# A change to a kernel

A Trainium2 kernel in Tile for eight cores. Each change is traced through the code before it is run; then its result is given, and at the end why.

## The inputs

From the reference program:

~~~python
D_MODEL = 2048
BATCH = 1
SEQ = 256
DEPTH = 1
SG_GROUPS = 8
SG_GROUP_DIM = 128
SG_WIDTH = SG_GROUPS * SG_GROUP_DIM
SG_CHUNK = 128
N_HEADS = 8
N_KV_HEADS = 2
HEAD_DIM = 128
Q_PER_KV = N_HEADS // N_KV_HEADS
Q_WIDTH = N_HEADS * HEAD_DIM
KV_WIDTH = N_KV_HEADS * HEAD_DIM
WINDOW = 128
BLOCK = 128
ROPE_THETA = 500000.0
ROT_DIM = HEAD_DIM // 4
N_BRANCHES = 2
D_FF = 5632
CONV_WIDTH = 3
EPS = 1e-6
MASK_VALUE = -1e30
IN_WIDTH = 2 * SG_WIDTH + Q_WIDTH + 2 * KV_WIDTH + N_BRANCHES * D_MODEL
kernel_name = "hybrid_sgmlp_swa_sink_convffn_block"
_drawn_inputs = setup_float32
def setup_float32(seed: int = 0) -> dict:
    key = jax.random.key(0)
    ks = jax.random.split(key, 20)
    f32 = jnp.float32
    def nrm(k, shape, scale):
        return jax.random.normal(k, shape, f32) * scale
    def gain(k, n):
        return 1.0 + 0.05 * jax.random.normal(k, (DEPTH, n), f32)
    return {
        "x": nrm(ks[0], (BATCH, SEQ, D_MODEL), 1.0),
        "norm_mix_pre": gain(ks[1], D_MODEL),
        "w_in": nrm(ks[2], (DEPTH, D_MODEL, IN_WIDTH), D_MODEL ** -0.5),
        "sg_ln_g": gain(ks[3], SG_WIDTH),
        "sg_ln_b": nrm(ks[4], (DEPTH, SG_WIDTH), 0.02),
        "sg_w": nrm(ks[5], (DEPTH, SG_GROUPS, SG_CHUNK, SG_CHUNK), SG_CHUNK ** -0.5),
        "sg_b": 1.0 + nrm(ks[6], (DEPTH, SG_GROUPS, SG_CHUNK), 0.05),
        "attn_sink": nrm(ks[7], (DEPTH, N_HEADS), 1.0),
        "w_branch_a": nrm(ks[8], (DEPTH, SG_WIDTH, D_MODEL), SG_WIDTH ** -0.5),
        "w_branch_b": nrm(ks[9], (DEPTH, Q_WIDTH, D_MODEL), Q_WIDTH ** -0.5),
        "w_out": nrm(ks[10], (DEPTH, D_MODEL, D_MODEL), D_MODEL ** -0.5),
        "norm_mix_post": gain(ks[11], D_MODEL),
        "norm_ffn_pre": gain(ks[12], D_MODEL),
        "w_up": nrm(ks[13], (DEPTH, D_MODEL, 2 * D_FF), D_MODEL ** -0.5),
        "conv_w": nrm(ks[14], (DEPTH, CONV_WIDTH, 2 * D_FF), CONV_WIDTH ** -0.5),
        "conv_b": nrm(ks[15], (DEPTH, 2 * D_FF), 0.01),
        "w_down": nrm(ks[16], (DEPTH, D_FF, D_MODEL), D_FF ** -0.5),
        "norm_ffn_post": gain(ks[17], D_MODEL),
    }
def setup_float32(seed=0):
    import zlib
    import numpy as np
    out = dict(_drawn_inputs(seed))
    spreads = {}
    factors = {'sg_ln_b': 5.192, 'attn_sink': 42.656, 'conv_b': 6.996}
    for name, (base, spread) in spreads.items():
        noise = np.random.default_rng([zlib.crc32(name.encode()), seed]).standard_normal(out[name].shape)
        drawn = base * np.exp(spread * noise) if base else spread * noise
        out[name] = __import__('jax').numpy.asarray(drawn.astype(out[name].dtype))
    for name, factor in factors.items():
        out[name] = (out[name] * factor).astype(out[name].dtype)
    return out
def setup_inputs():
    return {k: jnp.asarray(v).astype(jnp.bfloat16) for k, v in setup_float32(0).items()}
~~~

## The kernel

This version passes the check below.

~~~python
import numpy as np
from concourse import mybir
import concourse.bass as bass
from concourse.replica_groups import get_cc_xor_peer_info
ALL = ("core_a", "core_b", "hbm")
BF = mybir.dt.bfloat16
F32 = mybir.dt.float32
AF = mybir.ActivationFunctionType
OP = mybir.AluOpType
AX = mybir.AxisListType
ET = mybir.EngineType
P = 128
D = 2048
KD = 16
FF = 5632
FC = 704
EPS = 1e-6
SC = float(128 ** -0.5)
def input_shard_spec():
    return {
        "sg_ln_g": (None, ALL),
        "sg_ln_b": (None, ALL),
        "sg_w": (None, ALL, None, None),
        "sg_b": (None, ALL, None),
        "attn_sink": (None, ALL),
        "w_branch_a": (None, None, ALL),
        "w_branch_b": (None, None, ALL),
        "w_out": (None, None, ALL),
        "norm_mix_post": (None, ALL),
        "w_down": (None, None, ALL),
        "norm_ffn_post": (None, ALL),
    }
def _tables():
    pos = np.arange(256, dtype=np.float32)
    inv = np.float32(500000.0) ** (-np.arange(0, 32, 2, dtype=np.float32) / np.float32(32))
    ang = pos[:, None] * inv[None, :].astype(np.float32)
    cos, sin = np.cos(ang), np.sin(ang)
    base = np.concatenate([cos[:128], sin[:128], cos[128:], sin[128:]], 1)
    rope = np.zeros((8, 128, 66), np.float32)
    for c in range(8):
        rope[c, :, 0:64] = base
        rope[c, :, 64] = c in (0, 2)
        rope[c, :, 65] = c not in (0, 2)
    return rope
def kernel(tc, ins, outs):
    nc = tc.nc
    rope_d = nc.inline_tensor(_tables(), name="const_rope")
    with (
        tc.sbuf_pool(name="sb", bufs=1) as sb,
        tc.psum_pool(name="ps", bufs=1) as psp,
        nc.allow_non_contiguous_dma(reason="column slices"),
        tc.manual_schedule(engines={ET.PE, ET.DVE, ET.Activation, ET.Pool, ET.SP}),
    ):
        _emit(tc, nc, sb, psp, ins, outs, rope_d)
def _emit(tc, nc, sb, psp, ins, outs, rope_d):
    V, A, G, T, S = nc.vector, nc.scalar, nc.gpsimd, nc.tensor, nc.sync
    ds = bass.ds
    def st(shape, dt, name, tag=None):
        return sb.tile(shape, dt, name=name, tag=tag or name)
    PA = [psp.tile([P, 512], F32, name=f"PA{i}") for i in range(4)]
    PB = [psp.tile([P, 512], F32, name=f"PB{i}") for i in range(4)]
    x_r = ins["x"][0].rearrange("(t p) d -> p t d", p=P)
    xt = st([P, 2, D], BF, "xt")
    va = st([32, P], BF, "va")
    lngr = st([1, 2, P], BF, "lngr")
    cb = st([P, 384], BF, "cb")
    ident, mask0, mask1 = cb[:, 0:128], cb[:, 128:256], cb[:, 256:384]
    G.memset(cb[:], 0.0)
    G.affine_select(out=ident, in_=ident, compare_op=OP.not_equal, fill=1.0, base=0, pattern=[[-1, P]], channel_multiplier=1)
    for q in range(4):
        S.dma_start(out=xt[:, :, q * 512:q * 512 + 512], in_=x_r[:, :, q * 512:q * 512 + 512])
    A.dma_start(out=va[0:16, :], in_=ins["norm_mix_pre"][0].rearrange("(r c) -> r c", c=P))
    A.dma_start(out=va[16:32, :], in_=ins["norm_ffn_pre"][0].rearrange("(r c) -> r c", c=P))
    ps_ = S.partition_id()
    pg = G.partition_id()
    pv = V.partition_id()
    warm = st([1, 2], F32, "warm")
    V.memset(warm[:], 0.0)
    A.activation(warm[:], warm[:], AF.Gelu_apprx_tanh)
    onesb = st([P, P], BF, "onesb")
    V.memset(onesb[:], 1.0)
    onesf = st([P, P], F32, "onesf")
    V.memset(onesf[:], 1.0)
    mhalf = st([P, 2], F32, "mhalf")
    V.memset(mhalf[:], -0.5)
    cD = st([P, 2], BF, "cD")
    V.memset(cD[:, 0:1], 1.0 / D)
    V.memset(cD[:, 1:2], 2.0 / D)
    recent = []
    def load(out, in_, depth=3, after=None):
        b = S.dma_start(out=out, in_=in_)
        if after is not None:
            tc.add_manual_dep(b.ins, after.ins.name, mybir.DependencyInfo(mybir.DependencyClass.Sync, mybir.DependencyReason.DATA), reason="load after")
        if len(recent) >= depth:
            tc.add_manual_dep(b.ins, recent[-depth].ins.name, mybir.DependencyInfo(mybir.DependencyClass.Sync, mybir.DependencyReason.DATA), reason="load depth")
        recent.append(b)
    wkv = st([P, KD, 64], BF, "wkv")
    w1 = st([P, KD, 256], BF, "w1")
    wq = st([P, KD, P], BF, "wq")
    lng = st([P, 2, P], BF, "lng")
    sgw = st([P, P], BF, "sgw")
    wg = [st([P, KD, 256], BF, f"wg{b}") for b in range(2)]
    wbr = [st([P, 8, 256], BF, f"wbr{b}") for b in range(2)]
    wo = st([P, KD, 256], BF, "wo")
    g3b = st([P, 256], BF, "g3b")
    win_r = ins["w_in"][0].rearrange("(k p) c -> p k c", p=P)
    wup_r = ins["w_up"][0].rearrange("(k p) c -> p k c", p=P)
    quarters = [slice(j * 4, j * 4 + 4) for j in range(4)]
    for ks in (slice(0, 8), slice(8, 16)):
        load(wkv[:, ks, :], win_r[:, ks, ds(ps_ * 64 + 3072, 64)], 5)
    for ks in quarters:
        load(w1[:, ks, :], win_r[:, ks, ds((ps_ // 2) * 256 - (ps_ % 2) * 1024 + 1024, 256)], 5)
    for ks in quarters:
        load(wq[:, ks, :], win_r[:, ks, ds(ps_ * 128 + 2048, 128)])
    def load_wg(b, qs=quarters):
        for ks in qs:
            load(wg[b][:, ks, :], win_r[:, ks, ds(ps_ * 256 + (3584 + 2048 * b), 256)])
    load_wg(0, quarters[:2])
    S.dma_start(out=sgw[:], in_=ins["sg_w"][0, 0])
    vg = st([4, P], BF, "vg")
    S.dma_start(out=vg[0:2, :], in_=ins["norm_mix_post"][0].rearrange("(r c) -> r c", c=P))
    S.dma_start(out=vg[2:4, :], in_=ins["norm_ffn_pre"][0, ds(ps_ * 256, 256)].rearrange("(r c) -> r c", c=P))
    load_wg(0, quarters[2:])
    load_wg(1)
    sgb = st([1, P], BF, "sgb")
    sinkb = st([P, 1], BF, "sinkb")
    for b, n in ((1, "w_branch_b"), (0, "w_branch_a")):
        for ks in quarters[:2]:
            load(wbr[b][:, ks, :], ins[n][0].rearrange("(k p) c -> p k c", p=P)[:, ks, :])
    for ks in quarters:
        load(wo[:, ks, :], ins["w_out"][0].rearrange("(k p) c -> p k c", p=P)[:, ks, :], 3)
    wupA = st([P, KD, 2, 256], BF, "wupA")
    def load_wupA(q, after=(None, None)):
        ks = quarters[q]
        for g_ in range(2):
            load(wupA[:, ks, g_, :], wup_r[:, ks, ds(ps_ * FC + g_ * FF, 256)], 3, after[g_])
    load_wupA(0)
    wupB0 = st([P, 4, 2, 448], BF, "wupB0", "xt")
    wupB1 = st([P, 12, 2, 448], BF, "wupB1")
    def wB(k, g_, c):
        return wupB0[:, k, g_, c] if k < 4 else wupB1[:, k - 4, g_, c]
    def load_wupB():
        for k0 in range(0, 16, 2):
            for g_ in range(2):
                o = wupB0[:, k0:k0 + 2, g_, :] if k0 < 4 else wupB1[:, k0 - 4:k0 - 2, g_, :]
                load(o, wup_r[:, k0:k0 + 2, ds(ps_ * FC + (256 + g_ * FF), 448)], 3 if k0 < 4 else 4)
    rtab = st([P, 2, 2, 64], F32, "rtab")
    rt = st([P, 66], F32, "rt")
    G.dma_start(out=rt[:], in_=rope_d[ds(pg, 1), :, :].rearrange("o p c -> (o p) c"))
    A.dma_start(out=lngr[:, 0, :], in_=ins["sg_ln_g"][0:1, :])
    A.dma_start(out=lngr[:, 1, :], in_=ins["sg_ln_b"][0:1, :])
    A.dma_start(out=sgb[:], in_=ins["sg_b"][0])
    A.dma_start(out=sinkb[:], in_=ins["attn_sink"][0:1, 0:1].partition_broadcast(P))
    flat = "p r t c -> p r (t c)"
    rk = st([P, 8, 2, 64], BF, "rk")
    rs = st([P, 8, 2, 2], F32, "rs")
    aTa = st([P, 8, 256], BF, "aTa")
    bTx = st([P, 9, 256], BF, "bTx")
    bTa = bTx[:, 0:8, :]
    ma = [st([P, 8, 2, P], BF, f"ma{h}") for h in range(2)]
    sfb = [st([P, 8, 3], F32, f"sfb{h}") for h in range(2)]
    yaf = [st([P, 8, 128], F32, f"ya{h}") for h in range(2)]
    sa = [st([P, 8, 1], F32, f"sa{h}") for h in range(2)]
    sbb = [st([P, 8, 2], F32, f"sbb{h}") for h in range(2)]
    acta1 = st([P, 8, 2, 256], BF, "acta1")
    acta2 = st([P, 8, 2, 256], BF, "acta2")
    yav = [t[:].bitcast(BF)[:, :, 0:256] for t in yaf]
    uv = st([P, 2, 2, P], BF, "uv")
    shared = [t[:] for t in [uv, rk, rs, aTa, bTx, *ma, *yaf, *sa, *sbb, *sfb, acta1, acta2]]
    with tc.collective(replica_groups=[list(range(8))], shared_outs=shared, sems=28) as cc:
        sems = iter(cc.sems)
        def ag(dst, src, pat="R p f -> S p R f"):
            sem = next(sems)
            inc = cc.remote_dma_broadcast_einops(dst, src, remote_sem=sem, repeat=pat)
            cc.wait_inc(sem, inc, acquire=[dst])
        def swap_uv():
            sem, sent = next(sems), next(sems)
            incs = set()
            for arm in tc.SwitchCoreId([ET.Pool]):
                par = arm.logical % 2
                peer = get_cc_xor_peer_info(arm.logical, 1, node_id_4=arm.node_id_4)
                cc.remote_dma(uv[:, par], ge[:, 1 - par], remote_sem=sem, local_sem=sent, pid=peer.peer_pid, routing_id=peer.peer_routing_id, dma_engine_mask=peer.peer_dma_mask)
                n = bin(peer.peer_dma_mask).count("1")
                incs.add(n)
            (n,) = incs
            cc.wait_inc(sem, n, acquire=[uv[:]])
            return lambda: cc.wait_inc(sent, n, acquire_for_writing=[ge[:]], block_collective=True)
        def rsq(out, in_):
            G.tensor_tensor(out, in_, mhalf[0:in_.shape[0], 0:in_.shape[1]], OP.pow)
        def rowbc(dst_ps, r_col, name):
            dg = st([P, P], F32, name, "dg" + name[-1])
            V.tensor_scalar(dg[:], identf[:], r_col, None, OP.mult)
            return lambda: T.matmul(dst_ps, onesf[:], dg[:], start=True, stop=True)
        rtv = rt[:, 0:64].rearrange("p (t s c) -> p t s c", t=2, s=2)
        for t in range(2):
            G.tensor_copy(rtab[:, t, 0, 0:32].rearrange("p (a c) -> p a c", a=2), rtv[:, t, 0:1, :].to_broadcast([P, 2, 16]))
        G.tensor_scalar(rtab[:, :, 0, 32:48], rtv[:, :, 1, :], -1.0, None, OP.mult)
        G.tensor_copy(rtab[:, :, 0, 48:64], rtv[:, :, 1, :])
        G.tensor_scalar(rtab[:, :, 1, :], rtab[:, :, 0, :], rt[:, 64:65], None, OP.mult)
        G.tensor_scalar(rtab[:, :, 1, 0:32], rtab[:, :, 1, 0:32], rt[:, 65:66], None, OP.add)
        G.affine_select(out=mask0, in_=mask0, compare_op=OP.is_ge, fill=-1e30, base=0, pattern=[[-1, P]], channel_multiplier=1)
        G.affine_select(out=mask1, in_=mask1, compare_op=OP.is_ge, fill=-1e30, base=0, pattern=[[1, P]], channel_multiplier=-1)
        sx4 = st([P, 2, 2], F32, "sx4")
        jk = [st([P, 2, 2, 256], F32, "jka"), st([P, 2, 2, 256], F32, "jkb")]
        for c in range(2):
            for t in range(2):
                A.activation(jk[t][:].rearrange("p a b c -> p (a b c)").bitcast(BF)[:, c * 1024:(c + 1) * 1024], xt[:, t, c * 1024:(c + 1) * 1024], AF.Square, accum_out=sx4[:, t, c:c + 1])
        for _ in range(18):
            T.matmul(PB[2][:, 0:128], onesb[:], onesb[:], start=True, stop=True)
        gps = PB[3][:, 0:16].bitcast(BF)
        T.transpose(gps, va[:], ident[0:32, 0:32])
        gc = st([P, 32], F32, "gc")
        V.tensor_copy(gc[:], gps)
        g0c, g2c = gc[:, 0:16], gc[:, 16:32]
        identf = st([P, P], F32, "identf")
        V.tensor_copy(identf[:], ident)
        hT = st([P, KD, 256], BF, "hT")
        xg2 = st([P, KD, 256], BF, "xg2")
        sx = st([P, 2], F32, "sx")
        mx = st([P, 2], F32, "mx")
        rx = st([P, 2], F32, "rx")
        xps = []
        for q in range(4):
            xp = PA[q][:].bitcast(BF).rearrange("p (k c) -> p k c", k=4)
            xps.append(xp)
            for k in range(4):
                for t in range(2):
                    kk = q * 4 + k
                    T.transpose(xp[:, k, t * 128:(t + 1) * 128], xt[:, t, kk * 128:(kk + 1) * 128], ident)
            for k in range(4):
                V.tensor_scalar(hT[:, q * 4 + k, :], xp[:, k, :], g0c[:, q * 4 + k:q * 4 + k + 1], None, OP.mult)
            if q < 2:
                for k in range(4):
                    A.mul(xg2[:, q * 4 + k, :], xp[:, k, :], g2c[:, q * 4 + k:q * 4 + k + 1])
        G.tensor_tensor(sx[:], sx4[:, :, 0], sx4[:, :, 1], OP.add)
        G.tensor_scalar(mx[:], sx[:], 1.0 / D, EPS, OP.mult, OP.add)
        rsq(rx[:], mx[:])
        rxb = rx[:].unsqueeze(2)
        kvp = PB[0][:, 0:128].rearrange("p (t c) -> p t c", t=2)
        zp = [PB[1][:, 0:256], PB[2][:, 0:256]]
        def zpass(ks):
            for k in ks:
                for t in range(2):
                    T.matmul(zp[t], hT[:, k, t * 128:(t + 1) * 128], w1[:, k, :], start=(k == 0), stop=(k == KD - 1))
        for t in range(2):
            for k in range(KD):
                T.matmul(kvp[:, t, :], hT[:, k, t * 128:(t + 1) * 128], wkv[:, k, :], start=(k == 0), stop=(k == KD - 1))
                if t == 0 and k in (13, 15):
                    zpass([(k - 13) // 2])
        xo = st([P, 2, 256], BF, "xo")
        V.tensor_copy(xo[:], xt[:, :, ds(pv * 256, 256)])
        t1 = st([P, 2, 2, 32], F32, "t1")
        t2 = st([P, 2, 2, 32], F32, "t2")
        kvs = st([P, 2, 64], BF, "kvs")
        qb = st([P, 2, P], BF, "qb")
        V.tensor_tensor(rtab[:], rtab[:], rx[:].unsqueeze(2).unsqueeze(3).to_broadcast([P, 2, 2, 64]), OP.mult)
        V.tensor_tensor(t1[:, :, 1, :], kvp[:, :, 0:32], rtab[:, :, 1, 0:32], OP.mult)
        V.tensor_tensor(t2[:, :, 1, 0:16], kvp[:, :, 16:32], rtab[:, :, 1, 32:48], OP.mult)
        V.tensor_tensor(t2[:, :, 1, 16:32], kvp[:, :, 0:16], rtab[:, :, 1, 48:64], OP.mult)
        V.tensor_tensor(kvs[:, :, 32:64], kvp[:, :, 32:64], rxb.to_broadcast([P, 2, 32]), OP.mult)
        V.tensor_tensor(kvs[:, :, 0:32], t1[:, :, 1, :], t2[:, :, 1, :], OP.add)
        ag(rk[:], kvs[:], "R p t f -> S p R t f")
        for q in range(2, 4):
            for k in range(4):
                V.tensor_scalar(xg2[:, q * 4 + k, :], xps[q][:, k, :], g2c[:, q * 4 + k:q * 4 + k + 1], None, OP.mult)
        rb = [rowbc(PB[3][:, 256 + t * 128:384 + t * 128], rx[:, t:t + 1], f"dgx{t}") for t in range(2)]
        sinkf = st([P, 2], F32, "sinkf")
        V.tensor_copy(sinkf[:, 0:1], sinkb[:])
        V.tensor_scalar(sinkf[:, 1:2], sinkb[:], -1.0, None, OP.mult)
        zpass(range(2, KD))
        rbc = st([P, 256], F32, "rbc")
        ge = st([P, 2, 2, P], BF, "ge")
        lst = st([P, 2, 2], F32, "lst")
        junk = st([P, 256], BF, "junk")
        for t in range(2):
            A.activation(ge[:, :, t, :], zp[t].rearrange("p (r c) -> p r c", r=2), AF.Gelu_apprx_tanh, scale=rx[:, t:t + 1], accum_out=lst[:, t, 0:1])
        for t in range(2):
            A.activation(junk[:].rearrange("p (r c) -> p r c", r=2), ge[:, :, t, :], AF.Square, accum_out=lst[:, t, 1:2])
        A.activation(warm[:], mhalf[0:1, :], AF.Exp)
        V.tensor_copy(uv[:, ds(pv % 2, 1)].rearrange("p o t c -> p (o t) c"), ge[:, ds(pv % 2, 1)].rearrange("p o t c -> p (o t) c"))
        swapped = swap_uv()
        ag(rs[:], lst[:], "R p t f -> S p R t f")
        qp = [PA[t][:, 0:128] for t in range(2)]
        for t in range(2):
            for k in range(KD):
                T.matmul(qp[t], hT[:, k, t * 128:(t + 1) * 128], wq[:, k, :], start=(k == 0), stop=(k == KD - 1))
        def qrope(t):
            V.tensor_tensor(t1[:, t, 0, :], qp[t][:, 0:32], rtab[:, t, 0, 0:32], OP.mult)
            V.tensor_tensor(t2[:, t, 0, 0:16], qp[t][:, 16:32], rtab[:, t, 0, 32:48], OP.mult)
            V.tensor_tensor(t2[:, t, 0, 16:32], qp[t][:, 0:16], rtab[:, t, 0, 48:64], OP.mult)
            V.tensor_scalar(qb[:, t, 32:128], qp[t][:, 32:128], rx[:, t:t + 1], None, OP.mult)
        kq = st([P, 2, 2, 64], BF, "kq")
        vv = st([P, 2, 2, 64], BF, "vv")
        hb = (pv // 4) * 2
        qrope(0)
        V.tensor_copy(kq[:].rearrange("p t r c -> p r t c"), rk[:, ds(hb, 2), :, :])
        V.tensor_copy(vv[:].rearrange("p t r c -> p r t c"), rk[:, ds(hb + 4, 2), :, :])
        qrope(1)
        V.tensor_tensor(qb[:, :, 0:32], t1[:, :, 0, :], t2[:, :, 0, :], OP.add)
        kT = st([P, 256], BF, "kT")
        gb0 = [PA[2], PA[3]]
        gb1 = [[PB[1], PB[2]], [PA[0], PB[0]]]
        gmm = [(dt, k) for k in range(KD) for dt in range(2)]
        def gates(n):
            for _ in range(n):
                dt, k = gmm.pop(0)
                T.matmul(gb0[dt][:, 0:256], wg[0][:, k, dt * 128:(dt + 1) * 128], hT[:, k, :], start=(k == 0), stop=(k == KD - 1))
        def gates1(h):
            for k in range(KD):
                for dt in range(2):
                    T.matmul(gb1[h][dt][:, 0:128], wg[1][:, k, dt * 128:(dt + 1) * 128], hT[:, k, h * 128:(h + 1) * 128], start=(k == 0), stop=(k == KD - 1))
        kTp = PB[0][:, 128:256].bitcast(BF)
        for t in range(2):
            T.transpose(kTp[:, t * 128:(t + 1) * 128], kq[:, t].rearrange("p r c -> p (r c)"), ident)
        V.tensor_copy(kT[:], kTp)
        gates(4)
        for f in rb:
            f()
        V.tensor_copy(rbc[:], PB[3][:, 256:512])
        qTp = PB[3][:, 0:128].bitcast(BF)
        for t in range(2):
            T.transpose(qTp[:, t * 128:(t + 1) * 128], qb[:, t, :], ident)
        gates(4)
        qT = st([P, 256], BF, "qT")
        V.tensor_copy(qT[:], qTp)
        sp = PB[1][:].rearrange("p (h c) -> p h c", h=2)
        for h in range(2):
            T.matmul(sp[:, h, :], qT[:, h * 128:(h + 1) * 128], kT[:], start=True, stop=False)
            T.matmul(sp[:, h, (1 - h) * 128:(2 - h) * 128], ident, mask0 if h == 0 else mask1, start=False, stop=True)
        wTp = PB[2][:, 0:64].bitcast(BF)
        T.transpose(wTp, sgw[:], ident)
        lnp = PB[0][:, 256:512]
        T.matmul(lnp, onesb[0:1, :], lngr[:].rearrange("o a c -> o (a c)"), start=True, stop=True)
        gates(16)
        rm = st([P, 2], F32, "rm")
        V.tensor_reduce(rm[:], sp, AX.X, OP.max)
        nm = st([P, 2], F32, "nm")
        V.tensor_scalar(nm[:], rm[:], -SC, sinkf[:, 1:2], OP.mult, OP.min)
        es = st([P, 2], F32, "es")
        V.tensor_scalar(es[:], nm[:], sinkf[:, 0:1], None, OP.add)
        wT = st([P, P], BF, "wT")
        A.copy(wT[:], wTp)
        A.copy(lng[:].rearrange("p a c -> p (a c)"), lnp)
        pr = st([P, 2, 256], BF, "pr")
        dn = st([P, 2], F32, "dn")
        for h in range(2):
            A.activation(pr[:, h, :], sp[:, h, :], AF.Exp, bias=nm[:, h:h + 1], scale=SC, accum_out=dn[:, h:h + 1])
        ee = st([P, 2], F32, "ee")
        A.activation(ee[:], es[:], AF.Exp)
        ln = st([P, 2, 2], F32, "ln")
        V.tensor_reduce(ln[:], rs[:].rearrange("p (a b) t s -> p b t s a", b=2)[:, 0], AX.X, OP.add)
        V.tensor_scalar(ln[:], ln[:], 1.0 / 1024, None, OP.mult)
        mu2 = st([P, 2], F32, "mu2")
        V.tensor_tensor(mu2[:], ln[:, :, 0], ln[:, :, 0], OP.mult)
        var = st([P, 2], F32, "var")
        V.scalar_tensor_tensor(var[:], ln[:, :, 1], EPS, mu2[:], OP.add, OP.subtract)
        rl = st([P, 2], F32, "rl")
        rsq(rl[:], var[:])
        uTp = PB[2][:, 64:192].bitcast(BF)
        for t in range(2):
            T.transpose(uTp[:, t * 128:(t + 1) * 128], uv[:, 1, t, :], ident)
        uT = st([P, 256], BF, "uT")
        A.copy(uT[:], uTp)
        V.tensor_tensor(dn[:], dn[:], ee[:], OP.add)
        V.reciprocal(dn[:], dn[:])
        for h in range(2):
            V.tensor_scalar(pr[:, h, :], pr[:, h, :], dn[:, h:h + 1], None, OP.mult)
        vn = st([P, 2, P], BF, "vn")
        for t in range(2):
            V.tensor_scalar(vn[:, t, :], uv[:, 0, t, :], ln[:, t, 0:1], rl[:, t:t + 1], OP.subtract, OP.mult)
        V.tensor_tensor(vn[:], vn[:], lng[:, 0:1, :].to_broadcast([P, 2, P]), OP.mult)
        V.tensor_tensor(vn[:], vn[:], lng[:, 1:2, :].to_broadcast([P, 2, P]), OP.add)
        pTp = PB[3][:, 0:256].bitcast(BF).rearrange("p (h k c) -> p h k c", h=2, k=2)
        for h in range(2):
            for kt in range(2):
                T.transpose(pTp[:, h, kt, :], pr[:, h, kt * 128:(kt + 1) * 128], ident)
        pTs = st([P, 2, 2, P], BF, "pTs")
        A.copy(pTs[:], pTp)
        gates(4)
        vz = PB[0][:, 0:256].rearrange("p (t c) -> p t c", t=2)
        for t in range(2):
            T.matmul(vz[:, t, :], vn[:, t, :], wT[:], start=True, stop=False)
            T.matmul(vz[:, t, :], onesb[0:1, :], sgb[:], start=False, stop=True)
        bp = PA[1][:, 0:256].rearrange("p (h c) -> p h c", h=2)
        for h in range(2):
            for kt in range(2):
                T.matmul(bp[:, h, :], vv[:, kt].rearrange("p r c -> p (r c)"), pTs[:, h, kt, :], start=(kt == 0), stop=(kt == 1))
        gates(len(gmm))
        aT = st([P, 256], BF, "aT")
        V.tensor_tensor(aT[:], vz.rearrange("p t c -> p (t c)"), uT[:], OP.mult)
        swapped()
        ag(aTa[:], aT[:])
        bT = st([P, 256], BF, "bT")
        A.copy(bT[:], bp.rearrange("p h c -> p (h c)"))
        ag(bTa, bT[:])
        vb = st([4, P], BF, "vb")
        vx = st([5, 2, 4, P], BF, "vx")
        for gv_, off in ((0, 0), (1, FF)):
            G.dma_start(out=vx[:, gv_, 0:3, :], in_=ins["conv_w"][0, :, ds(pg * FC + off, 640)].rearrange("j (r c) -> r j c", c=P))
            G.dma_start(out=vx[:, gv_, 3, :], in_=ins["conv_b"][0, ds(pg * FC + off, 640)].rearrange("(r c) -> r c", c=P))
            G.dma_start(out=vb[0:3, gv_ * 64:gv_ * 64 + 64], in_=ins["conv_w"][0, :, ds(pg * FC + (off + 640), 64)])
            G.dma_start(out=vb[3:4, gv_ * 64:gv_ * 64 + 64], in_=ins["conv_b"][0:1, ds(pg * FC + (off + 640), 64)])
        th = [st([P, 2, 256], BF, f"th{b}") for b in range(2)]
        zgt = st([P, 2, 2, 256], F32, "zgt", "jkb")
        for dt in range(2):
            V.tensor_tensor(zgt[:, 0, dt], gb0[dt][:, 0:256], rbc[:], OP.mult)
        A.activation(th[0][:], zgt[:, 0], AF.Tanh, scale=0.5)
        def tanh1(h):
            hs = slice(h * 128, (h + 1) * 128)
            for dt in range(2):
                V.tensor_tensor(zgt[:, 1, dt, hs], gb1[h][dt][:, 0:128], rbc[:, hs], OP.mult)
            A.activation(th[1][:, :, hs], zgt[:, 1, :, hs], AF.Tanh, scale=0.5)
        gates1(0)
        xoT = PA[0][:, 0:256].bitcast(BF).rearrange("p (d c) -> p d c", d=2)
        vgp = PA[0][:, 256:258].bitcast(BF)
        T.transpose(vgp, vg[:], ident[0:4, 0:4])
        for dt in range(2):
            for t in range(2):
                T.transpose(xoT[:, dt, t * 128:(t + 1) * 128], xo[:, t, dt * 128:(dt + 1) * 128], ident)
        tanh1(0)
        vc = st([P, 56], F32, "vc")
        V.memset(vc[:], 0.0)
        V.tensor_copy(vc[:, 0:4], vgp)
        g1o, g2o = vc[:, 0:2], vc[:, 2:4]
        g12 = st([P, 2], F32, "g12")
        V.tensor_tensor(g12[:], g1o, g2o, OP.mult)
        xg1 = st([P, 2, 256], BF, "xg1")
        V.tensor_tensor(xg1[:], xoT, g1o.unsqueeze(2).to_broadcast([P, 2, 256]), OP.mult)
        wdt = [st([P, 3, 5, 256], BF, "wd0", "wg0"), st([P, 3, 5, 256], BF, "wd1", "wg1"), st([P, 9, 256], BF, "wd2", "w1"), st([P, 1, 5, 256], BF, "wd3", "wq")]
        wdh = wdt[2][:, 5:9]
        wds = [wdt[0][:, 0], wdt[0][:, 1], wdt[0][:, 2], wdt[1][:, 0], wdt[1][:, 1], wdt[1][:, 2], wdt[2][:, 0:5], wdt[3][:, 0]]
        gbt = st([P, 2, 2, 2, P], F32, "gbt", "jka")
        brb = [[[PA[1], PB[3]], [PB[1], PB[2]]], [[PA[1], PB[3]], [PA[2], PA[3]]]]
        m = [st([P, 2, P], BF, f"m{h}") for h in range(2)]
        def branch(b, src, h, dt):
            hs = slice(h * 128, (h + 1) * 128)
            p_ = brb[h][b][dt][:, hs]
            for r in range(8):
                T.matmul(p_, wbr[b][:, r, dt * 128:(dt + 1) * 128], src[:, r, hs], start=(r == 0), stop=(r == 7))
            V.scalar_tensor_tensor(gbt[:, h, b, dt, :], th[b][:, dt, hs], 1.0, p_, OP.add, OP.mult)
        for h in range(2):
            if h == 1:
                gates1(1)
                tanh1(1)
            for dt in range(2):
                branch(0, aTa, h, dt)
            for dt in range(2):
                branch(1, bTa, h, dt)
                mlast = V.tensor_tensor(m[h][:, dt, :], gbt[:, h, 0, dt, :], gbt[:, h, 1, dt, :], OP.add)
                ag(ma[h][:, :, dt, :], m[h][:, dt, :])
        yb = [[PA[2][:, 0:128], PA[3][:, 0:128]], [PB[1][:, 0:128], PB[2][:, 0:128]]]
        spq = [PB[0][:, 0:4], PB[3][:, 0:4]]
        ss = [st([P, 4], F32, f"ss{h}") for h in range(2)]
        q1 = [st([P, 2, P], BF, f"q1{h}", f"m{h}") for h in range(2)]
        q2 = [st([P, 2, P], BF, f"q2{h}") for h in range(2)]
        q3 = [st([P, 2, P], BF, f"q3{h}") for h in range(2)]
        y1 = [st([P, 2, P], BF, f"y1{h}") for h in range(2)]
        y2 = [st([P, 2, P], BF, f"y2{h}") for h in range(2)]
        sr = [st([P, 4], F32, f"sr{h}") for h in range(2)]
        m1 = [st([P, 1], F32, f"m1{h}") for h in range(2)]
        r1 = [st([P, 1], F32, f"r1{h}") for h in range(2)]
        e1 = [st([P, 1], F32, f"e1{h}") for h in range(2)]
        r2 = [st([P, 1], F32, f"r2{h}") for h in range(2)]
        r1b = [st([P, P], BF, f"r1b{h}") for h in range(2)]
        r2b = st([P, 256], F32, "r2b")
        mvt = st([P, 2, KD, P], BF, "mvt", "hT")
        rpb = [PB[0][:, 128:256], PB[3][:, 128:256]]
        rp2 = [PA[0][:, 256:384], PB[0][:, 256:384]]
        spr = [PB[0][:, 0:4], PA[1][:, 256:260]]
        def wout(h, half, n=0):
            for dt in range(2):
                for r in range(8):
                    T.matmul(yb[h][dt], wo[:, 2 * r + half, dt * 128:(dt + 1) * 128], ma[h][:, r, half, :], start=(half == 0 and r == 0), stop=(half == 1 and r == 7))
        def ysum(h, j, q, c):
            sp_ = spr[h] if j else spq[h]
            for dt in range(2):
                T.matmul(sp_[:, j:j + 1], q[:, dt, :], cD[:, c:c + 1], start=(dt == 0), stop=(dt == 1))
        def y_first(h):
            for dt in range(2):
                A.activation(q1[h][:, dt, :], yb[h][dt], AF.Square)
                if h == 0:
                    V.tensor_scalar(y2[h][:, dt, :], yb[h][dt], g12[:, dt:dt + 1], None, OP.mult)
            if h == 1:
                for dt in range(2):
                    A.mul(y2[h][:, dt, :], yb[h][dt], g12[:, dt:dt + 1])
        def keep_warm(n):
            for _ in range(n):
                T.matmul(PA[1][:, 256:384], onesb[:], onesb[:], start=True, stop=True)
        def y_send(h):
            ysum(h, 0, q1[h], 0)
            V.tensor_scalar(ss[h][:, 0:1], spq[h][:, 0:1], 4 * EPS / 8, None, OP.add)
            ag(sa[h][:], ss[h][:, 0:1])
            ag(yav[h].rearrange("p r (t c) -> p r t c", t=2), y2[h][:], "R p t f -> S p R t f")
        def y_second(h):
            for dt in range(2):
                A.activation(q3[h][:, dt, :], yb[h][dt], AF.Square, scale=g1o[:, dt:dt + 1])
                b = V.tensor_tensor(q2[h][:, dt, :], yb[h][dt], xg1[:, dt, h * 128:(h + 1) * 128], OP.mult)
            for dt in range(2):
                A.mul(y1[h][:, dt, :], yb[h][dt], g1o[:, dt:dt + 1])
            return b
        def send_s(h):
            ysum(h, 1, q2[h], 1)
            ysum(h, 2, q3[h], 0)
            V.tensor_copy(ss[h][:, 1:3], spr[h][:, 1:3])
            ag(sbb[h][:], ss[h][:, 1:3])
        def row1(h):
            V.tensor_reduce(m1[h][:], sa[h][:].rearrange("p r s -> p s r"), AX.X, OP.add)
            rsq(r1[h][:], m1[h][:])
        def row1b(h):
            return rowbc(rpb[h], r1[h][:], f"dg1{h}")
        def mv_a(h, gs, rb_=None):
            rb_ = r1b[h][:] if rb_ is None else rb_
            for r0, n in gs:
                yv = yav[h][:, r0:r0 + n, :].rearrange("p r (t c) -> p r t c", t=2)
                V.tensor_tensor(mvt[:, h, 2 * r0:2 * (r0 + n), :].rearrange("p (r t) c -> p r t c", t=2), yv, rb_.unsqueeze(1).unsqueeze(2).to_broadcast([P, n, 2, P]), OP.mult)
        def mv_b(h, gs):
            for r0, n in gs:
                ks = slice(2 * r0, 2 * (r0 + n))
                V.tensor_tensor(mvt[:, h, ks, :], mvt[:, h, ks, :], xg2[:, ks, h * 128:(h + 1) * 128], OP.add)
        def row2(h):
            V.tensor_reduce(sr[h][:, 1:3], sbb[h][:].rearrange("p r s -> p s r"), AX.X, OP.add)
            V.scalar_tensor_tensor(e1[h][:], sr[h][:, 2:3], r1[h][:], sr[h][:, 1:2], OP.mult, OP.add)
            V.tensor_scalar(e1[h][:], e1[h][:], r1[h][:], mx[:, h:h + 1], OP.mult, OP.add)
            rsq(r2[h][:], e1[h][:])
        def row2d(h):
            return rowbc(rp2[h], r2[h][:], f"dg2{h}")
        def row2c(h):
            V.tensor_copy(r2b[:, h * 128:(h + 1) * 128], rp2[h])
        wout(0, 0)
        wout(0, 1)
        y_first(0)
        y_send(0)
        first = y_second(0)
        vps = PA[0][:, 0:32].bitcast(BF)
        T.transpose(vps[:, 4:8], vb[:], ident[0:4, 0:4])
        for i in range(8):
            T.transpose(vps[:, 8 + i * 6:13 + i * 6], vx[:, i // 4, i % 4, :], ident[0:5, 0:5])
        V.tensor_copy(vc[:, 4:8], vps[:, 4:8])
        V.tensor_copy(vc[:, 8:56].rearrange("p (a b) -> p a b", b=6)[:, :, 0:5], vps[:, 8:56].rearrange("p (a b) -> p a b", b=6)[:, :, 0:5])
        load_wupA(1, (mlast, first))
        load_wupA(2)
        load_wupA(3)
        load_wupB()
        for r in range(8):
            load(wds[r], ins["w_down"][0, r * FC:r * FC + 640, :].rearrange("(i p) c -> p i c", p=P))
        wout(1, 0)
        wout(1, 1)
        y_first(1)
        row1(0)
        f0 = row1b(0)
        f0()
        g1_, g2_, g3_ = ((0, 1), (1, 1)), ((2, 2), (4, 2)), ((6, 2),)
        mv_a(0, g1_[:1], rpb[0])
        y_send(1)
        keep_warm(7)
        mv_b(0, g1_[:1])
        A.copy(r1b[0][:], rpb[0])
        mv_a(0, g1_[1:])
        mv_b(0, g1_[1:])
        mv_a(0, g2_[:1])
        mv_b(0, g2_[:1])
        send_s(0)
        row1(1)
        mv_a(0, g2_[1:])
        mv_b(0, g2_[1:])
        f1 = row1b(1)
        mv_a(0, g3_)
        mv_b(0, g3_)
        up1 = st([P, 2, 2, 258], BF, "up1")
        up2 = st([P, 2, 2, 258], BF, "up2")
        up3 = st([P, 3, 258], BF, "up3")
        for u_ in (up1[:].rearrange("p a b c -> p (a b) c"), up2[:].rearrange("p a b c -> p (a b) c"), up3[:]):
            G.memset(u_[:, :, 0:1], 0.0)
            G.memset(u_[:, :, 257:258], 0.0)
        def wcol(gv_, j, i):
            o = 4 + j if i == 5 else 8 + (gv_ * 4 + j) * 6 + i
            return vc[:, o:o + 1]
        def conv(dst, src, gv_, i, lo, n):
            A.activation(dst, src[:, lo + 1:lo + 1 + n], AF.Identity, bias=wcol(gv_, 3, i), scale=wcol(gv_, 1, i))
            V.scalar_tensor_tensor(dst, src[:, lo:lo + n], wcol(gv_, 0, i), dst, OP.mult, OP.add)
            V.scalar_tensor_tensor(dst, src[:, lo + 2:lo + 2 + n], wcol(gv_, 2, i), dst, OP.mult, OP.add)
        def glu2(up, i0, lo, n, name, dst):
            cv = st([P, 2, 2, 256], BF, name + "c", "cv")
            for gv_ in range(2):
                for j in range(2):
                    conv(cv[:, gv_, j, 0:n], up[:, gv_, j, :], gv_, i0 + j, lo, n)
            gl = st([P, 2, 256], BF, name + "g", "gl")
            A.activation(gl[:, :, 0:n], cv[:, 0, :, 0:n], AF.Gelu_apprx_tanh)
            ac = st([P, 2, 256], BF, name + "a")
            b = V.tensor_tensor(ac[:, :, 0:n], gl[:, :, 0:n], cv[:, 1, :, 0:n], OP.mult)
            ag(dst[:, :, :, lo:lo + n], ac[:, :, 0:n], "R p i f -> S p R i f")
            return b
        wmix = st([P, KD, P], BF, "wmix", "wbr0")
        bank1 = [PA, PB]
        def block1(h, extra):
            for k in range(KD):
                for j in range(4):
                    T.matmul(bank1[h][j][:, 0:128], wupA[:, k, j // 2, (j % 2) * 128:(j % 2) * 128 + 128], mvt[:, h, k, :], start=(k == 0), stop=(k == KD - 1))
                if k in extra:
                    extra[k]()
        def mid0():
            f1()
            A.copy(r1b[1][:], rpb[1])
            mv_a(1, g1_)
            mv_b(1, g1_)
            row2(0)
            y_second(1)
            mid.append(row2d(0))
            mv_a(1, g2_)
            mv_b(1, g2_)
        mid = []
        block1(0, {8: mid0})
        def mid1():
            mid[0]()
            send_s(1)
            mv_a(1, g3_)
            row2c(0)
            mv_b(1, g3_)
            for j in range(4):
                V.tensor_tensor(up1[:, j // 2, j % 2, 1:129], bank1[0][j][:, 0:128], r2b[:, 0:128], OP.mult)
        block1(1, {3: mid1})
        glu2(up1[:], 0, 0, 127, "b1h0", acta1[:])
        row2(1)
        f3 = row2d(1)
        for g_ in range(2):
            G.tensor_copy(wmix[:, 0:4, g_ * 64:g_ * 64 + 64], wupB0[:, :, g_, 384:448])
            G.tensor_copy(wmix[:, 4:16, g_ * 64:g_ * 64 + 64], wupB1[:, :, g_, 384:448])
        mva = [mvt[:, :, k, :] for k in range(KD)]
        for k in range(KD):
            for j in range(2):
                for g_ in range(2):
                    T.matmul(bank1[0][g_ * 2 + j][:, 0:256], wB(k, g_, slice(j * 128, (j + 1) * 128)), mva[k], start=(k == 0), stop=(k == KD - 1))
            if k == 7:
                f3()
                row2c(1)
                for j in range(4):
                    V.tensor_tensor(up1[:, j // 2, j % 2, 129:257], bank1[1][j][:, 0:128], r2b[:, 128:256], OP.mult)
                glu2(up1[:], 0, 127, 129, "b1h1", acta1[:])
        for j in (0, 2, 1, 3):
            V.tensor_tensor(up2[:, j // 2, j % 2, 1:257], bank1[0][j][:, 0:256], r2b[:], OP.mult)
        c2a = glu2(up2[:], 2, 0, 256, "c2", acta2[:])
        for u in range(2):
            load(wdh[u * 64:u * 64 + 64], ins["w_down"][0].rearrange("(j u q) c -> u q j c", u=2, q=FC)[u, 640:704], 5, c2a)
        load(g3b[:], ins["norm_ffn_post"][0:1, :].partition_broadcast(P), 5, c2a)
        x2s = []
        def residual():
            for h in range(2):
                xp2 = PA[1 + h][:, 256:384].bitcast(BF)
                for dt in range(2):
                    T.transpose(xp2[:, dt * 128:(dt + 1) * 128], y1[h][:, dt, :], ident)
                x2 = st([P, 256], BF, f"x2{h}")
                V.scalar_tensor_tensor(x2[:], xp2, r1[h][:], xo[:, h, :], OP.mult, OP.add)
                x2s.append(x2)
        for k in range(KD):
            for g_ in range(2):
                T.matmul(bank1[1][g_][:, 0:256], wB(k, g_, slice(256, 384)), mva[k], start=(k == 0), stop=(k == KD - 1))
            T.matmul(bank1[1][2][:, 0:256], wmix[:, k, :], mva[k], start=(k == 0), stop=(k == KD - 1))
            if k == 8:
                residual()
        for j in range(3):
            V.tensor_tensor(up3[:, j, 1:257], bank1[1][j][:, 0:256], r2b[:], OP.mult)
        cv3 = st([P, 3, 256], BF, "cv3")
        for j in range(3):
            conv(cv3[:, j, :], up3[:, j, :], j % 2, 5 if j == 2 else 4, 0, 256)
        gl3 = st([P, 2, 256], BF, "gl3")
        ac3 = st([P, 2, 256], BF, "ac3")
        A.activation(gl3[:, 0, :], cv3[:, 0, :], AF.Gelu_apprx_tanh)
        V.tensor_tensor(ac3[:, 0, :], gl3[:, 0, :], cv3[:, 1, :], OP.mult)
        ag(aTa[:], ac3[:, 0, :])
        A.activation(gl3[64:128, 1, :], cv3[0:64, 2, :], AF.Gelu_apprx_tanh)
        V.tensor_tensor(ac3[64:128, 1, :], gl3[64:128, 1, :], cv3[64:128, 2, :], OP.mult)
        V.tensor_tensor(ac3[0:64, 1, :], gl3[64:128, 1, :], cv3[64:128, 2, :], OP.mult)
        ag(bTx[64:128, 0:8, :], ac3[64:128, 1, :])
        ag(bTx[0:64, 1:9, :], ac3[0:64, 1, :])
        fp = [[PA[0][:, 0:256]], [PA[1][:, 0:128], PA[2][:, 0:128]]]
        cols = [[slice(0, 256)], [slice(0, 128), slice(128, 256)]]
        fgs = [st([P, 256], F32, "fgs0", "ge"), st([P, 256], F32, "fgs1", "xg1")]
        sq = [st([P, 3], F32, f"sq{h}") for h in range(2)]
        G.memset(sq[0][:, 1:2], 0.0)
        for h in range(2):
            G.memset(sq[h][:, 2:3], EPS / 8)
        def down(h, i, r):
            hs = slice(h * 128, (h + 1) * 128)
            for d, p_ in enumerate(fp[h]):
                T.matmul(p_, (acta1, acta2)[i // 2][:, r, i % 2, hs], wds[r][:, i, cols[h][d]], start=(i == 0 and r == 0), stop=False)
        def last(h):
            hs = slice(h * 128, (h + 1) * 128)
            for d, p_ in enumerate(fp[h]):
                for r in range(8):
                    T.matmul(p_, aTa[:, r, hs], wds[r][:, 4, cols[h][d]], start=False, stop=False)
                for j in range(4):
                    T.matmul(p_, bTx[:, 2 * j + 1, hs], wdh[:, j, cols[h][d]], start=False, stop=(j == 3))
                A.activation(junk[:, cols[h][d]], p_, AF.Square, scale=float(D ** -0.5), accum_out=sq[h][:, d:d + 1])
                V.tensor_tensor(fgs[h][:, cols[h][d]], p_, g3b[:, cols[h][d]], OP.mult)
            ag(sfb[h][:], sq[h][:])
        def finish(h, parts):
            f_ = st([P, 1], F32, f"fs{h}")
            r3 = st([P, 1], F32, f"r3{h}")
            o = st([P, 256], BF, f"o{h}")
            V.tensor_reduce(f_[:], sfb[h][:], AX.XY, OP.add)
            rsq(r3[:], f_[:])
            b = V.scalar_tensor_tensor(o[:], fgs[h][:], r3[:], x2s[h][:], OP.mult, OP.add)
            for u in range(parts):
                ps = slice(u * P // parts, (u + 1) * P // parts)
                ag(yav[h][ps], o[ps])
            return b
        def store(h, u, after=None):
            b = S.dma_start(out=outs[0][0, h * 128 + u * 64:h * 128 + u * 64 + 64, :].rearrange("p (r c) -> p r c", r=8), in_=yav[h][u * 64:u * 64 + 64])
            if after is not None:
                tc.add_manual_dep(b.ins, after.ins.name, mybir.DependencyInfo(mybir.DependencyClass.Sync, mybir.DependencyReason.DATA), reason="store after")
        for r in range(8):
            for h, i in ((0, 0), (0, 1), (1, 0), (1, 1)):
                down(h, i, r)
        for i in (2, 3):
            for r in range(8):
                down(0, i, r)
        last(0)
        for i in (2, 3):
            for r in range(8):
                down(1, i, r)
        finish(0, 1)
        last(1)
        store(0, 0)
        b = finish(1, 2)
        store(0, 1, b)
        store(1, 0)
        store(1, 1)
~~~

## The check

Each version is built for the chip and then run in the instruction-level simulator with its race detector on. The run must end, and the outputs must be finite and agree with the reference within bounds. A version can fail by a data race, a semaphore race, a deadlock, NaN or inf, wrong values, a read of memory that it has not written, or a refusal by the build. The simulator fills memory that was never written with NaN and refuses most reads of bytes that still belong to an earlier tile. Tile gives a tile its slot at its first write; tiles of one tag take their slots in the order in which the code first writes them, while other ready work may be reordered; a deadlock over slots is found when the kernel is built.

## Change 1, to the kernel above

~~~diff
--- before.py
+++ after.py
@@ -87,7 +87,7 @@
     V.memset(cD[:, 0:1], 1.0 / D)
     V.memset(cD[:, 1:2], 2.0 / D)
     recent = []
-    def load(out, in_, depth=3, after=None):
+    def load(out, in_, depth=4, after=None):
         b = S.dma_start(out=out, in_=in_)
         if after is not None:
             tc.add_manual_dep(b.ins, after.ins.name, mybir.DependencyInfo(mybir.DependencyClass.Sync, mybir.DependencyReason.DATA), reason="load after")
@@ -313,14 +313,11 @@
         for t in range(2):
             T.transpose(kTp[:, t * 128:(t + 1) * 128], kq[:, t].rearrange("p r c -> p (r c)"), ident)
         V.tensor_copy(kT[:], kTp)
-        gates(4)
-        for f in rb:
-            f()
-        V.tensor_copy(rbc[:], PB[3][:, 256:512])
-        qTp = PB[3][:, 0:128].bitcast(BF)
+        gates(6)
+        qTp = PB[2][:, 256:384].bitcast(BF)
         for t in range(2):
             T.transpose(qTp[:, t * 128:(t + 1) * 128], qb[:, t, :], ident)
-        gates(4)
+        gates(2)
         qT = st([P, 256], BF, "qT")
         V.tensor_copy(qT[:], qTp)
         sp = PB[1][:].rearrange("p (h c) -> p h c", h=2)
@@ -331,7 +328,18 @@
         T.transpose(wTp, sgw[:], ident)
         lnp = PB[0][:, 256:512]
         T.matmul(lnp, onesb[0:1, :], lngr[:].rearrange("o a c -> o (a c)"), start=True, stop=True)
-        gates(16)
+        for f in rb:
+            f()
+        gates(12)
+        ln = st([P, 2, 2], F32, "ln")
+        V.tensor_reduce(ln[:], rs[:].rearrange("p (a b) t s -> p b t s a", b=2)[:, 0], AX.X, OP.add)
+        V.tensor_scalar(ln[:], ln[:], 1.0 / 1024, None, OP.mult)
+        mu2 = st([P, 2], F32, "mu2")
+        V.tensor_tensor(mu2[:], ln[:, :, 0], ln[:, :, 0], OP.mult)
+        var = st([P, 2], F32, "var")
+        V.scalar_tensor_tensor(var[:], ln[:, :, 1], EPS, mu2[:], OP.add, OP.subtract)
+        rl = st([P, 2], F32, "rl")
+        rsq(rl[:], var[:])
         rm = st([P, 2], F32, "rm")
         V.tensor_reduce(rm[:], sp, AX.X, OP.max)
         nm = st([P, 2], F32, "nm")
@@ -341,35 +349,27 @@
         wT = st([P, P], BF, "wT")
         A.copy(wT[:], wTp)
         A.copy(lng[:].rearrange("p a c -> p (a c)"), lnp)
+        vn = st([P, 2, P], BF, "vn")
+        for t in range(2):
+            V.tensor_scalar(vn[:, t, :], uv[:, 0, t, :], ln[:, t, 0:1], rl[:, t:t + 1], OP.subtract, OP.mult)
+        V.tensor_tensor(vn[:], vn[:], lng[:, 0:1, :].to_broadcast([P, 2, P]), OP.mult)
+        V.tensor_tensor(vn[:], vn[:], lng[:, 1:2, :].to_broadcast([P, 2, P]), OP.add)
         pr = st([P, 2, 256], BF, "pr")
         dn = st([P, 2], F32, "dn")
         for h in range(2):
             A.activation(pr[:, h, :], sp[:, h, :], AF.Exp, bias=nm[:, h:h + 1], scale=SC, accum_out=dn[:, h:h + 1])
         ee = st([P, 2], F32, "ee")
         A.activation(ee[:], es[:], AF.Exp)
-        ln = st([P, 2, 2], F32, "ln")
-        V.tensor_reduce(ln[:], rs[:].rearrange("p (a b) t s -> p b t s a", b=2)[:, 0], AX.X, OP.add)
-        V.tensor_scalar(ln[:], ln[:], 1.0 / 1024, None, OP.mult)
-        mu2 = st([P, 2], F32, "mu2")
-        V.tensor_tensor(mu2[:], ln[:, :, 0], ln[:, :, 0], OP.mult)
-        var = st([P, 2], F32, "var")
-        V.scalar_tensor_tensor(var[:], ln[:, :, 1], EPS, mu2[:], OP.add, OP.subtract)
-        rl = st([P, 2], F32, "rl")
-        rsq(rl[:], var[:])
         uTp = PB[2][:, 64:192].bitcast(BF)
         for t in range(2):
             T.transpose(uTp[:, t * 128:(t + 1) * 128], uv[:, 1, t, :], ident)
         uT = st([P, 256], BF, "uT")
         A.copy(uT[:], uTp)
+        V.tensor_copy(rbc[:], PB[3][:, 256:512])
         V.tensor_tensor(dn[:], dn[:], ee[:], OP.add)
         V.reciprocal(dn[:], dn[:])
         for h in range(2):
             V.tensor_scalar(pr[:, h, :], pr[:, h, :], dn[:, h:h + 1], None, OP.mult)
-        vn = st([P, 2, P], BF, "vn")
-        for t in range(2):
-            V.tensor_scalar(vn[:, t, :], uv[:, 0, t, :], ln[:, t, 0:1], rl[:, t:t + 1], OP.subtract, OP.mult)
-        V.tensor_tensor(vn[:], vn[:], lng[:, 0:1, :].to_broadcast([P, 2, P]), OP.mult)
-        V.tensor_tensor(vn[:], vn[:], lng[:, 1:2, :].to_broadcast([P, 2, P]), OP.add)
         pTp = PB[3][:, 0:256].bitcast(BF).rearrange("p (h k c) -> p h k c", h=2, k=2)
         for h in range(2):
             for kt in range(2):
~~~

### Trace

1. Hunks in order.
- `load`: default depth 3 becomes 4. It touches only calls with no depth: `wq`, `wg`, `wbr`, `wds`.
- Q transposes: the `rb` matmuls and the `rbc` copy leave. `gates(4)` becomes `gates(6)`, the second `gates(4)` becomes `gates(2)`, and `qTp` moves from `PB[3][:, 0:128]` to `PB[2][:, 256:384]`.
- After `lnp`: the `rb` matmuls enter, `gates(16)` becomes `gates(12)`, and the `ln`/`mu2`/`var`/`rl` block enters ahead of `rm`.
- `vn` moves ahead of `pr`; the `rbc` copy now follows `uT`; the old blocks go. No tag or shape changes.

2. Gate count. `gmm` has 16*2 = 32 entries. Old: 4+4+16+4 = 28, remainder 4. New: 6+2+12+4 = 24, remainder 8, drained by `gates(len(gmm))` before `zgt` reads `gb0`. Trip 0 is (dt 0, k 0) with start set. Trip 12, at k=6, continues a sum. Trip 31 is (1, 15) with stop. Each dt owns a whole bank, PA[2] or PA[3], and no inserted matmul writes those banks, so no foreign `first_mm` clears their bits.

3. Does `qTp` overwrite live bytes in PB[2]? `zp[1]` is columns 0:256; `qTp` is 128 fp32 columns, 256 to 383, holding 256 bf16. Bytes are disjoint, yet the bank is shared, and a PE write beside an ACT read there would collide by the Trainium skill's PSUM page. The last reader of `zp[1]` is the gelu writing `ge`. The vector copy into `uv` reads `ge`, and stands before both `qrope` calls on the same in-order engine; the transposes read `qb`, written later still. The data chain orders them, and Tile also tracks the bank.

4. The transposes clear PB[2]'s bits. The open group there would be `zpass`, but it ends at k=15 earlier on PE. Next in the bank is `wTp` at 0:64, while `V.tensor_copy(qT[:], qTp)` reads. The `sp` matmuls need `qT` and precede `wTp` on PE, so that read is over. `uTp` at 64:192 does not overlap `wTp`, and same-bank reads by ACT are tracked.

5. PB[3]. `gps` was read long before by the `gc` copy. Both `rb` matmuls write 256:384 and 384:512 with start and stop; the second clears bits but keeps data. Their diagonals use tags "dg0" and "dg1"; the next tiles of those tags are written in `row1b`, far later. The copy of `rbc` now precedes `pTp` in code, and `pTp` also needs `pr`, normalised after that copy on DVE. So writer, reader and next writer are ordered. The first readers of `rbc`, the `zgt` multiplies, still come after.

6. Are moved values written under those names first? `ln` reads `rs`, acquired by `ag(rs[:], lst[:], ...)` earlier. `vn` reads `uv[:, 0]` (acquired in `swap_uv`, plus the local copy), `rl` (the preceding `rsq`) and `lng`, whose `A.copy` from `lnp` now stands directly above. `onesb` and `lngr` feed `lnp` unchanged. All are present.

7. Can the new order deadlock? DVE now waits for `rs` before `rm`, so `nm` and ACT's Exp wait behind remote data. A peer's `rs` send needs `lst` from its gelu and Square, which depend on `zp` and `rx`; its Pool prefix needs `ge` and earlier collectives. None of these needs a DVE instruction after `ln`. DVE then waits on Pool for `rl`; Pool's next work, `swapped()` and `ag(aTa...)`, comes after `rsq(rl...)`. DVE's `vn` waits for ACT's `lng`, and ACT reaches that after `wT`, before any Exp. ACT's Exp waits for `nm`, which precedes `vn` on DVE. PE's `rb` reads `dg` and `onesf`, both written before. No edge points backward, so no cycle exists.

8. Loads with depth 4: `wq` quarter 0 waits on `recent[-4]`, the first `w1` quarter; each later default call likewise waits on an older load. Dependencies only point back. Do slot or data orders rely on depth? `wds[0]` goes into tag "wg0", whose readers, the `gates` matmuls, precede it; Tile tracks the release. Wide flight was already present through depth-5 calls, and destinations are distinct. Consumers wait on their own load's completion, so the throttle carries no data order.

9. Operand legality: every moved op keeps its engine. `rsq` on Pool touches only SBUF. The `qT` copy has one PSUM source. `vn` reads SBUF inputs all starting at partition 0. Arithmetic is the same.

10. Weighing: no fault remains. The riskiest new access is `qTp` in the bank of `zp[1]`, closed by the `uv` copy from `ge` preceding `qrope` on DVE; second is the late `rbc` copy, closed by its place ahead of the `pr` scaling that `pTp` needs. The forecast is a pass.

Verdict before the run: it passes the check (chance of passing: 93 in 100).

### Result

The version passed the check.

## Why change 1 passed

A near version read memory that it had not written, or went out of bounds:

~~~text
concourse.bass_interp.WorkerFailure: Worker process crashed during simulation: 1 (exit code 1), 3 (exit code 1), 4 (exit code 1), 7 (exit code 1)
Worker 1 raised RuntimeError: Attempt to read data for sbuf tensor lng_145 (id: 18) accessed memory that's uninitialized
(The other workers' errors are in this exception's `raised`, and on stderr.)
~~~

From that version to this one:

~~~diff
--- before.py
+++ after.py
@@ -347,4 +347,7 @@
         es = st([P, 2], F32, "es")
         V.tensor_scalar(es[:], nm[:], sinkf[:, 0:1], None, OP.add)
+        wT = st([P, P], BF, "wT")
+        A.copy(wT[:], wTp)
+        A.copy(lng[:].rearrange("p a c -> p (a c)"), lnp)
         vn = st([P, 2, P], BF, "vn")
         for t in range(2):
@@ -352,7 +355,4 @@
         V.tensor_tensor(vn[:], vn[:], lng[:, 0:1, :].to_broadcast([P, 2, P]), OP.mult)
         V.tensor_tensor(vn[:], vn[:], lng[:, 1:2, :].to_broadcast([P, 2, P]), OP.add)
-        wT = st([P, P], BF, "wT")
-        A.copy(wT[:], wTp)
-        A.copy(lng[:].rearrange("p a c -> p (a c)"), lnp)
         pr = st([P, 2, 256], BF, "pr")
         dn = st([P, 2], F32, "dn")
~~~

The place most easily broken is the moved `vn` block. It reads `lng` in `V.tensor_tensor(vn[:], vn[:], lng[:, 0:1, :]...` and again with `lng[:, 1:2, :]`. The printed kernel's only write to `lng` is `A.copy(lng[:].rearrange("p a c -> p (a c)"), lnp)`. In this version that copy stands above both reads, so Tile traces the write first and makes the Vector reads wait for it.

In the near version the copy of `wT` and the copy of `lng` stand after the `vn` lines; nothing else differs in the lines shown. There the reads are traced when no write to `lng` exists, so no wait on the copy can be built. Worker 1's message names `lng_145` as uninitialized, which fits those lines; that the first of the two `V.tensor_tensor` reads is the one that raised is likely. Before change 1 the `vn` block stood well below the copy, and that order protected it.

The rule comes from the code's write order, the language's tracking of dependencies by traced access, and the message: a read waits only for writes traced before it. The `qTp` and `rbc` moves also hold, since this version passed. Behaviour on the chip: not run.

The trace in hindsight. The forecast was right. Step 6 decided it: it names `lng` and the `A.copy` that "now stands directly above", the very order the near version lacks. Step 7 has one false phrase: ACT reaches the `lng` copy "before any Exp"; `A.activation(warm[:], mhalf[0:1, :], AF.Exp)` is issued earlier, and only the Exp calls for `pr` and `ee` follow. Its no-cycle finding does not depend on that. Step 2's gate counts recount to 28 with 4 left and 24 with 8 left. The pass settles, for the simulator, the doubts over `qTp` in PB[2], the late `rbc` copy and the Vector wait on `rs`.

To carry over. When a block of reads is moved up in a Tile kernel, list every operand's writer and check that the write, here the `lng` copy on another engine, still stands above the first read in the code.
